# A change to a kernel

A Trainium2 kernel in raw Bass. Each change is traced through the code before it is run; then its result is given, and at the end why.

## The inputs

From the reference program:

~~~python
D_MODEL = 1024
BATCH = 1
SEQ = 256
DEPTH = 1
PLE_DIM = 256
MLA_HEADS = 8
MLA_NOPE_DIM = 64
MLA_ROPE_DIM = 32
MLA_V_DIM = 64
Q_LORA_RANK = 384
KV_LORA_RANK = 256
SB_HEADS = 8
SB_HEAD_DIM = 64
MLA_WIDTH = MLA_HEADS * MLA_V_DIM
SB_WIDTH = SB_HEADS * SB_HEAD_DIM
MIX_WIDTH = MLA_WIDTH + SB_WIDTH
IN_SPLITS = (Q_LORA_RANK,
             Q_LORA_RANK + KV_LORA_RANK,
             Q_LORA_RANK + KV_LORA_RANK + MLA_ROPE_DIM,
             Q_LORA_RANK + KV_LORA_RANK + MLA_ROPE_DIM + SB_WIDTH,
             Q_LORA_RANK + KV_LORA_RANK + MLA_ROPE_DIM + 2 * SB_WIDTH)
IN_COLS = Q_LORA_RANK + KV_LORA_RANK + MLA_ROPE_DIM + 3 * SB_WIDTH
ROPE_THETA = 10000.0
Q_BLOCK = 128
N_EXPERTS = 32
TOP_K = 4
D_FF = 1024
SWIGLU_LIMIT = 7.0
SWIGLU_ALPHA = 1.702
EXPERT_BLOCK = 128
RMS_EPS = 1e-6
MAX_POS_OFFSET = 4096
N_ATTN_HEADS = 8
HEAD_DIM = 64
D_ATTN = N_ATTN_HEADS * HEAD_DIM
MOBA_BLOCK = 256
MOBA_TOPK = 3
Q_CHUNK = 16
N_BUCKETS = 32
MAX_DISTANCE = 128
def setup_inputs(seed=0):
    out = dict(first_inputs(seed))
    for name, value in second_inputs(seed + 1).items():
        if name != "x":
            out[name + "_2"] = value
    return out
def setup_inputs(seed=0):
    import zlib
    import numpy as np
    out = dict(_drawn_inputs(seed))
    spreads = {}
    factors = {'b_gu': 8.0,
     'b_dn': 8.0,
     'g_ple': 6.768,
     'b_r_2': 23.438,
     'b_i_2': 8.0,
     'b_conv_ffn_2': 3.468}
    for name, (base, spread) in spreads.items():
        noise = np.random.default_rng([zlib.crc32(name.encode()), seed]).standard_normal(out[name].shape)
        drawn = base * np.exp(spread * noise) if base else spread * noise
        out[name] = __import__('jax').numpy.asarray(drawn.astype(out[name].dtype))
    for name, factor in factors.items():
        out[name] = (out[name] * factor).astype(out[name].dtype)
    return out
~~~

## The kernel

This version passes the check below. Parts that the changes do not touch are left out, as marked.

~~~python
import math
from contextlib import ExitStack
import numpy as np
import concourse.bass as bass
from concourse import mybir
F32 = mybir.dt.float32
F32R = mybir.dt.float32r
I32 = mybir.dt.int32
U32 = mybir.dt.uint32
ALU = mybir.AluOpType
ACT = mybir.ActivationFunctionType
AX = mybir.AxisListType
P = 128
T = 256
D = 1024
KD = D // P
NE = 32
# ... lines 18 to 34 left out
def bucket_table():
    oh = np.zeros((33, 512), np.float32)
# ... lines 37 to 42 left out
        oh[b, m] = 1.0
# ... lines 44 to 49 left out
        self.sem, self.base, n = sem, {}, 0
# ... lines 51 to 56 left out
class Steps:
    def __init__(self, sem):
        self.sem, self.n = sem, 0
    def up(self):
        self.n += 1
        return 1
    def now(self):
        return self.sem, self.n
class Banks:
# ... lines 66 to 68 left out
    def take(self, b=None):
        if b is None:
            b = self.next
            self.next = (b + 1) % 8
        self.uses[b] += 1
        return b, self.uses[b] - 1
    def takes(self, n):
        return [self.take() for _ in range(n)]
# ... lines 77 to 82 left out
def build_program(nc, I, out):
    ctx = ExitStack()
    with ctx:
        def sb(name, shape, dt=F32):
            return ctx.enter_context(nc.sbuf_tensor(name, shape, dt))
        def sem(name):
            return ctx.enter_context(nc.semaphore(name))
        def bc(ap, shape):
# ... lines 91 to 98 stand in the diff
        ident = sb("ident", [P, P])
        cols = sb("cols", [P, 272])
        msk = sb("msk", [P, 3, T])
        sm = sb("sm", [P, 320])
        wr = sb("wr", [P, KD, NE])
        gp = sb("gp", [P, KD])
        posi = sb("posi", [P, 2], I32)
        ps = ctx.enter_context(nc.psum_tensor("ps", [P, 8, 512], F32))
        skew = nc.dram_tensor("skew", [8, 16, 512], F32, kind="Internal").ap()
        def ar(off, *shape):
            n = int(np.prod(shape))
            v = arena[:, off:off + n]
            if len(shape) == 2:
                v = v.rearrange("p (a b) -> p a b", a=shape[0])
            elif len(shape) == 3:
                v = v.rearrange("p (a b c) -> p a b c", a=shape[0], b=shape[1])
            return v
# ... lines 116 to 123 left out
        gate = sm[:, 224:288].rearrange("p (t e) -> p t e", t=2)
# ... lines 125 to 154 left out
        S = [x.bitcast(F32) for x in Sr]
# ... lines 156 to 163 left out
        glu, lin, sig, actv = (ar(6144 + 512 * i, 512) for i in range(4))
# ... lines 165 to 169 left out
        i32, tri, mk, oh = ar(10368, NE), ar(10400, P), ar(10528, 2, NE), ar(10592, 2, 4, NE)
# ... lines 171 to 198 left out
        def vec(name, k):
            if name == "g_final":
                return I[name].rearrange("(k p) -> k p", p=P)
            return I[name].rearrange("a (k p) -> (a k) p", p=P)
# ... lines 203 to 211 left out
        stage_row(0, "w_conv_lru_2", I["w_conv_lru_2"].rearrange("a j (k p) -> (a j k) p", p=P), 16)
        stage_row(1, "w_conv_ffn_2", I["w_conv_ffn_2"][0, 0:2].rearrange("j (k p) -> (j k) p", p=P), 88)
        stage_row(2, "w_conv_ffn_2b", I["w_conv_ffn_2"][0, 2:3].rearrange("j (k p) -> (j k) p", p=P), 44)
        stage_row(2, "b_conv_ffn_2", vec("b_conv_ffn_2", 44), 44)
        n_staged = [sum(t == tile for t, _, _ in staged) for tile in range(4)]
        def col(name, k=0):
            tile, r = rows[name]
            c = col0[tile] + r + k
            return cols[:, c:c + 1]
# ... lines 221 to 230 stand in the diff
            turn["order"], turn["at"] = order, 0
        def load(src, n_cols, place=None, **shape):
            i = place
            if place is None:
                i = turn["order"][turn["at"] % len(turn["order"])]
                turn["at"] += 1
            dst = places[i][:, 0:n_cols]
            if shape:
                dst = dst.rearrange("p (a b) -> p a b", **shape)
            count[i] += 1
            loads.append((dst, src, i, sorted({held[j] for j in members[i] if j in held}), count[i]))
            held.update({j: len(loads) - 1 for j in members[i]})
            return len(loads) - 1
        def slot(n, a=None):
            v = places[loads[n][2]]
            return v if a is None else v[:, 0:a[0] * a[1]].rearrange("p (a b) -> p a b", a=a[0])
        def kload(src, k0, nk, c0, nc_):
            return load(src[k0 * P:(k0 + nk) * P, c0:c0 + nc_].rearrange("(k p) n -> p k n", p=P), nk * nc_, a=nk)
        def cload(src, c0):
            return load(src[:, c0:c0 + 256].rearrange("(k p) n -> p k n", p=P), 2048, a=KD)
        w_in, w_o = I["w_in"][0], I["w_o"][0]
# ... lines 252 to 254 left out
        L_uq = [kload(I["w_uq"][0], 0, 1, 0, 768), kload(I["w_uq"][0], 1, 2, 0, 768)]
        L_ukv = kload(I["w_ukv"][0], 0, 2, 0, 1024)
        L_o = {j: kload(w_o, 2 * j, 2, 0, 1024) for j in (2, 3, 0, 1)}
        L_gu, L_dn = {}, {}
        def gu_rows(x, m):
            c, i = m // 2, 2 * (m % 2)
            return I["w_gu"][0, x, 512 * c:512 * c + 512, :].rearrange("(p i) n -> p i n", i=4)[:, i:i + 2]
        def load_gu(x, k, place):
            L_gu.setdefault(x, {})[k] = load(gu_rows(x, k // 2)[:, k % 2], 2048, place=place)
        def load_gu_pair(x, m):
            n = load(gu_rows(x, m), 4096, a=2)
            L_gu.setdefault(x, {}).update({2 * m: n, 2 * m + 1: n})
        def dn_rows(x, c):
            return I["w_dn"][0, x, 512 * c:512 * c + 512, :].rearrange("(p i) n -> p i n", i=4)
        def load_dn(x):
            n = load(dn_rows(x, 0), 4096, a=4)
            if x < NE - 1:
# ... lines 272 to 286 stand in the diff
        for x in range(1, NE):
            for m in range(KD // 2 if x > 1 else 0):
# ... lines 289 to 297 stand in the diff
        L2_xr = [cload(w2, 1536 + 256 * j) for j in range(2)]
        L2_qk = [cload(w2, 256 * j) for j in range(4)]
        L2_gr = [cload(w2, 2048 + 256 * j) for j in range(2)]
        L2_v = [kload(w2, 4 * j, 4, 1024, 512) for j in range(2)]
        L2_o = [kload(I["w_out_2"][0], 2 * j, 2, 0, 1024) for j in (2, 3, 0, 1)]
        wup = I["w_up_2"][0]
        L2_up = [cload(wup, half * 2816 + i * 256) for i in range(11) for half in range(2)]
        L2_dn = [kload(I["w_down_2"][0], 2 * j, 2, 0, 1024) for j in range(11)]
        SPL = (L_qk + L_a + L_v + L_uq + [L_ukv] + [L_o[j] for j in (2, 3, 0, 1)] + L_pg + L2_xr + L2_qk + L2_gr + L2_v + L2_o
               + L2_up + L2_dn)
        order = {n: s for s, n in enumerate(SPL)}
        s_land = [sem(f"s_land{i}") for i in range(len(places))]
        BK = Banks([sem(f"s_full{b}") for b in range(8)], [sem(f"s_out{b}") for b in range(8)])
        full, taken = BK.full, BK.out
# ... lines 312 to 321 left out
        squares = Events(sem("s_squares"), attn=2, c=4, sb=2, mla=2, moe=2, ple=2, fin=4, mix=4, ffn=2, end=4)
        means = Events(sem("s_means"), attn=1, c=1, sb=1, mla=1, moe=2, ple=1, fin=2, mix=2, ffn=2, end=2)
        roots = Events(sem("s_roots"), attn=1, c=1, sb=1, mla=1, moe=2, ple=1, fin=2, mix=2, ffn=2, end=2)
        s_kT = sem("s_k_scaled")
        normed = Events(sem("s_normed"), attn=1, c=1, sb=1, mla=1, gates=1, fin=1, ffn=1)
        x_hi = Events(sem("s_x_hi"), attn=4, c=3, sb=2, mla=2, ple=4, fin=2, fin2=2, lru=4, aT=2, ffn=4)
# ... lines 328 to 334 left out
        s_qr, s_kh = sem("s_q_roped"), sem("s_k_heads")
        s_hi10, s_lo10 = sem("s_uq_hi"), sem("s_uq_lo")
        shift1, shift2 = sem("s_shift1"), sem("s_shift2")
        exps1, exps2 = sem("s_exps1"), sem("s_exps2")
# ... lines 339 to 345 stand in the diff
        s_used = sem("s_ring_used")
        s_glu, s_lin, s_sig, s_actv = sem("s_glu"), sem("s_lin"), sem("s_sig"), sem("s_actv")
        s_Sg = sem("s_sg")
        s_Ex = sem("s_one_hot")
# ... lines 350 to 362 left out
        take, takes = BK.take, BK.takes
        U_c3 = take()
# ... lines 365 to 388 left out
        U_pos = take()
        GB, LB, DB, TB = 4, 5, 6, 7
        U_gath = {(0, i): take(i) for i in range(4)}
        U_up, U_dn, U_turn, U_pT, U_gs = {}, {}, {}, {}, {}
        U_y, used_at = None, {}
        def plan_place(i):
            U_pT[i], U_gs[i] = take(TB), take(DB)
        def plan_down(x):
            U_dn[x] = take(DB)
        n_used = 0
        for x in range(NE):
            if x == 1 or x and x % 2 == 0:
                plan_place(x // 2)
            if x == 1:
                U_turn[0] = take(TB)
            if x in (2, 3):
# ... lines 405 to 411 stand in the diff
            if x == 0:
                continue
            plan_down(x - 1)
            for j in range(4):
                n_used += j < 3
                used_at[L_dn[x - 1][j]] = (s_used, n_used) if j < 3 else BK.filled(U_dn[x - 1])
            if x == 1:
                U_y = [[take(0), take(1)], [take(2), take(3)]]
            if x == MOST:
                U_most = take(TB)
            if x in (2, 3):
                U_gath[1, 2 * x - 3] = take(TB)
            if 4 <= x < NE - 4:
                U_gath[x // 4 + 1, x % 4] = take(TB)
            U_turn[x] = take(TB)
            if x == EMB - 1:
                U_pp0 = take(TB)
            if x == EMB:
                U_pp = [[take(TB) for _ in range(2)] for _ in range(2)]
# ... lines 431 to 487 left out
        def whole(use, n=512):
            return ps[:, use[0], 0:n]
# ... lines 490 to 500 left out
        def _(e):
# ... lines 502 to 505 left out
            for n, (dst, src, i, before, _) in enumerate(loads):
                if n == L_gu[OVX + 1][0]:
                    e.wait_ge(s_over, 1)
                    most = e.value_load(over, min_val=0, max_val=T)
                    with e.If(most >= CAP + 1):
                        e.wait_ge(*BK.filled(U_dn[OVX - 1]))
                        e.wait_ge(s_set, 1 + 2 * MORE)
                        with e.Fori(0, MORE * NE) as r:
                            e.dma_start(wgu_o.rearrange("p (c i) n -> p c i n", i=4), I["w_gu"][0, bass.ds(r % NE, 1), :, :].rearrange(
                                "a (c p i) n -> p (a c) i n", p=P, i=4)).then_inc(o_d, 16)
                            e.dma_start(bgo[0:1, :], I["b_gu"][0, bass.ds(r % NE, 1), :]).then_inc(o_d, 16)
                            e.wait_ge(o_p, r * 6 + 3)
                            e.dma_start(wdn_o, I["w_dn"][0, bass.ds(r % NE, 1), :, :].rearrange(
# ... lines 519 to 524 left out
                    pass
                elif i == 12:
                    e.wait_ge(s_blo, 2)
                elif i == 13:
# ... lines 529 to 535 stand in the diff
                if n == 0:
                    e.dma_start(dst[:, 0:4], src[:, 0:4]).then_inc(s_first, 16)
                    e.dma_start(dst[:, 4:8], src[:, 4:8]).then_inc(s_land[i], 16)
                    continue
                e.dma_start(dst, src).then_inc(s_land[i], 16)
# ... lines 541 to 549 left out
        def _(e):
# ... lines 551 to 566 left out
            for t in range(2):
                e.dma_start(posi[:, t:t + 1],
                            I["positions"][0, t * P:(t + 1) * P].rearrange("(p a) -> p a", a=1)).then_inc(s_pos, 16)
            e.dma_start(invf, bc(I["c_inv_freq"], [P, 16])).then_inc(s_inv, 16)
# ... lines 571 to 573 left out
            e.dma_start(brt, bc(I["b_router"], [P, 32])).then_inc(s_brt, 16)
            e.dma_start(oht, I["c_bucket"]).then_inc(s_oht, 16)
            e.wait_ge(s_rel0, 1)
            e.dma_start(rel[0:32, :], I["rel_bias_2"]).then_inc(s_rel, 16)
            e.dma_start(wr[:, :, :], I["w_router"][0].rearrange("(k p) e -> p k e", p=P)).then_inc(s_wr, 16)
# ... lines 579 to 581 left out
            for c in range(2):
                for part in range(2):
                    q = 64 * c + 32 * part
                    e.dma_start(braw[q:q + 32].rearrange("e (g n) -> e g n", g=2),
                                I["b_gu"][0].rearrange("e (g c n) -> e c g n", g=2, c=2)[:, c]).then_inc(s_bgu, 16)
# ... lines 587 to 599 left out
            e.dma_start(gp.rearrange("p (c i) -> p c i", i=4),
                        I["g_moe"].rearrange("a (c p i) -> p (a c) i", p=P, i=4)).then_inc(s_gp, 16)
            e.dma_start(bdn[0:NE, :], I["b_dn"][0]).then_inc(s_bdn, 16)
            e.wait_ge(*pool["eoh", 1])
            e.wait_ge(*BK.filled(U_o[1][1]))
            for x in range(NE):
                if x >= 2:
                    e.wait_ge(*BK.filled(U_up[x - 2][1]))
                e.tensor_copy(Ex[x % 2].rearrange("p (c s) -> p c s", c=2),
                              bc(Eoh[:, :, x:x + 1], [P, 2, CAP])).then_inc(s_Ex, 1)
                if x == 2:
                    e.dma_start(prow2, I["p"][0, 0].rearrange("(t p) d -> p t d", p=P)).then_inc(s_p, 16)
            e.wait_ge(*BK.filled(U_dn[NE - 1]))
            e.dma_start(gfin, bc(I["g_final"].rearrange("(a d) -> a d", a=1), [P, D])).then_inc(s_gfin, 16)
# ... lines 614 to 631 left out
            e.dma_start(gmix, bc(I["g_post_mix_2"], [P, D])).then_inc(s_gmix, 16)
            e.dma_start(gffn, bc(I["g_post_ffn_2"], [P, D])).then_inc(s_gffn, 16)
# ... lines 634 to 644 left out
        def _(e):
# ... lines 646 to 699 left out
            for i in range(2):
                e.wait_ge(s_below, 1 + i)
                e.activation(l_two[i], l_two[i], ACT.Exp).then_inc(own.sem, own.up())
# ... lines 703 to 731 left out
            for t in range(2):
                e.wait_ge(*BK.filled(U_v[t]))
                e.activation(vs[:, t, :], whole(U_v[t]), ACT.Copy, scale=r0[:, t:t + 1]).then_inc(taken[U_v[t][0]], 1)
# ... lines 735 to 758 left out
            for g, x in enumerate(U_wl):
                e.wait_ge(*BK.filled(x))
                e.activation(Z[:, g * 512:(g + 1) * 512], whole(x), ACT.Copy).then_inc(taken[x[0]], 1)
# ... lines 762 to 765 left out
            for g in (1, 3, 5):
                e.wait_ge(*BK.filled(U_wm[g]))
                e.activation(PT[:, g * 512:(g + 1) * 512], whole(U_wm[g]), ACT.Copy).then_inc(taken[U_wm[g][0]], 1)
# ... lines 769 to 786 left out
            e.activation(uTp[:, 0, :], whole(U_uT[0][0]), ACT.Copy).then_inc(taken[U_uT[0][0][0]], 1)
            def rows_hi(t, c):
                e.wait_ge(s_scale, t + 1)
                e.activation(uhi[:, t, c].rearrange("q (i p) -> q i p", i=4), by_rows(h[:, t, c]), ACT.Copy,
                             scale=rs[:, t:t + 1]).then_inc(s_uhi, 1)
# ... lines 792 to 795 left out
            e.activation(uTp[:, 2, :], whole(U_uT[1][0]), ACT.Copy).then_inc(taken[U_uT[1][0][0]], 1)
# ... lines 797 to 801 left out
            def gather(j, i):
                x = U_gath[j, i]
                if j >= 2:
                    e.wait_ge(*BK.filled(U_up[4 * j - 5][1]))
                e.wait_ge(*BK.filled(x))
                for a in range(2):
                    y = e.activation(xg[j % 2][:, 2 * i + a, :], ps[:, x[0], a * 256:(a + 1) * 256], ACT.Copy,
                                     scale=gp[:, 2 * i + a:2 * i + a + 1])
                y.then_inc(taken[x[0]], 1)
            def turn(x):
# ... lines 812 to 816 left out
            def gates(x):
                e.wait_ge(s_glu, x + 1)
                e.activation(sig, glu, ACT.Sigmoid, scale=1.702).then_inc(s_sig, 1)
            def place(i):
# ... lines 821 to 830 left out
            def more_rounds():
                with e.If(most >= CAP + 1):
                    e.wait_ge(s_set, 1 + 2 * MORE)
                    with e.Fori(0, MORE * NE) as r:
# ... lines 835 to 841 left out
                        e.activation(sig, glu, ACT.Sigmoid, scale=1.702).then_inc(o_a, 1)
# ... lines 843 to 846 left out
            e.wait_ge(s_gp, 16)
# ... lines 848 to 852 left out
            for x in range(1, NE):
# ... lines 854 to 866 left out
                if x == 2:
                    lam = cols[:, col0[0] + rows["lam_2"][1]:col0[0] + rows["lam_2"][1] + 4]
                    e.activation(lam0, lam, ACT.Abs).then_inc(own.sem, own.up())
                    e.wait_ge(*own.now())
                    e.activation(lam0, lam0, ACT.Exp, scale=-1.0).then_inc(own.sem, own.up())
# ... lines 872 to 959 left out
            for t in range(2):
                e.wait_ge(*BK.filled(U_v2[t]))
                e.activation(v2[:, t, :], whole(U_v2[t]), ACT.Copy, scale=rs[:, t:t + 1]).then_inc(taken[U_v2[t][0]], 1)
# ... lines 963 to 965 left out
            for c in range(4):
                e.wait_ge(s_lru, c + 1)
                e.activation(X[:, 0, 4 + c, :], xr[:, c, :], ACT.Copy).then_inc(x_hi.sem, 1)
            split(31)
            split(32)
            for k in (0, 2):
                e.wait_ge(*BK.filled(U_aT[k // 2]))
                e.activation(X[:, 0, k:k + 2, :], in_two(U_aT[k // 2]), ACT.Copy).then_inc(x_hi.sem, 1)
# ... lines 974 to 1006 left out
            def inner(k):
# ... lines 1008 to 1014 left out
                e.activation(X[:, 0, k % 8, :], fT[:, k, :], ACT.Copy).then_inc(s_fhi, 1)
# ... lines 1016 to 1045 left out
        def _(e):
            own = Steps(dve_own)
            def step(x):
                x.then_inc(own.sem, own.up())
# ... lines 1050 to 1076 left out
            def columns_in(tile, use, event):
                e.wait_ge(*BK.filled(use))
                n = used[tile]
                e.tensor_copy(cols[:, col0[tile]:col0[tile] + n], whole(use, n)).then_inc(taken[use[0]], 1)
# ... lines 1081 to 1119 left out
            e.tensor_scalar(ak, ak, -1.0, math.pi / 2, ALU.mult, ALU.add).then_inc(angle.sem, 1)
            e.wait_ge(*BK.filled(U_rs))
            e.tensor_copy(rsb1, whole(U_rs, T)).then_inc(taken[U_rs[0]], 1)
# ... lines 1123 to 1144 left out
            for tile in range(3):
                e.wait_ge(*BK.filled(U_c[tile]))
                n = used[tile]
                e.tensor_copy(cols[:, col0[tile]:col0[tile] + n], whole(U_c[tile], n)).then_inc(taken[U_c[tile][0]], 1)
# ... lines 1149 to 1156 left out
            for par in range(2):
                x = U_z0[par]
                e.wait_ge(*BK.filled(x))
                e.scalar_tensor_tensor(out=Z0[:, 4 * par:4 * par + 4, :], in0=in_four(x), scalar=rqs[:, 0:1],
                                       in1=bc(msk[:, 1, P:T].unsqueeze(1), [P, 4, P]), op0=ALU.mult,
                                       op1=ALU.add).then_inc(taken[x[0]], 1)
            minus_abs(Z[:, 0:1024], L[:, 0:1024], U_z0)
            for par in range(2):
                for i in range(2):
                    x = U_z1[par][i]
                    e.wait_ge(*BK.filled(x))
                    e.scalar_tensor_tensor(out=Z1[:, 4 * par + 2 * i:4 * par + 2 * i + 2, :], in0=in_two(x), scalar=rqs[:, 1:2],
                                           in1=bc(msk[:, 1, :].unsqueeze(1), [P, 2, T]), op0=ALU.mult,
                                           op1=ALU.add).then_inc(taken[x[0]], 1)
# ... lines 1171 to 1185 left out
            def stick_end(i, ready):
                z, l_, lh, n = stick_parts(i)
                e.wait_ge(*ready)
                e.tensor_tensor(l_, l_, z, ALU.add).then_inc(sticks, 1)
            def stick_end_pairs(a, ready):
                e.wait_ge(*ready)
                e.tensor_tensor(pairs_of(L1, a), pairs_of(L1, a), pairs_of(Z1, a), ALU.add).then_inc(sticks, 1)
# ... lines 1193 to 1246 left out
            for j, x in enumerate(U_m0):
                e.wait_ge(*BK.filled(x))
                e.scalar_tensor_tensor(out=S0[:, 4 * j:4 * j + 4, :], in0=in_four(x), scalar=MLS,
                                       in1=bc(msk[:, 0, P:T].unsqueeze(1), [P, 4, P]), op0=ALU.mult,
                                       op1=ALU.add).then_inc(taken[x[0]], 1)
            summed = stick_scans(1, (2, 3, 6, 7), above)
            stick_end_pairs(1, summed)
            for j, x in enumerate(U_m1):
                e.wait_ge(*BK.filled(x))
                e.scalar_tensor_tensor(out=S1[:, 2 * j:2 * j + 2, :], in0=in_two(x), scalar=MLS,
                                       in1=bc(msk[:, 0, :].unsqueeze(1), [P, 2, T]), op0=ALU.mult,
                                       op1=ALU.add).then_inc(taken[x[0]], 1)
# ... lines 1259 to 1268 left out
            for t in range(2):
                e.wait_ge(*BK.filled(U_so[t]))
                e.tensor_copy(sbh[:, t, :], whole(U_so[t])).then_inc(taken[U_so[t][0]], 1)
# ... lines 1272 to 1274 left out
            for g in (0, 2, 4):
                e.wait_ge(*BK.filled(U_wm[g]))
                e.tensor_copy(PT[:, g * 512:(g + 1) * 512], whole(U_wm[g])).then_inc(taken[U_wm[g][0]], 1)
# ... lines 1278 to 1306 left out
            def add_o(t, n):
# ... lines 1308 to 1310 left out
                e.tensor_tensor(hs, hs, whole(x), ALU.add).then_inc(taken[x[0]], 1)
            def turned_out(t):
                x = U_uT[t][1]
                e.wait_ge(*BK.filled(x))
                e.tensor_copy(uTp[:, 2 * t + 1, :], whole(x)).then_inc(taken[x[0]], 1)
            def scaled(t):
                e.wait_ge(*roots["moe", t])
                e.reciprocal(rs[:, t:t + 1], rs[:, t:t + 1]).then_inc(s_scale, 1)
                e.wait_ge(s_scale, t + 1)
            def rows_lo(t, c, n):
                e.wait_ge(s_uhi, n)
                e.scalar_tensor_tensor(out=ulo[:, t, c].rearrange("q (i p) -> q i p", i=4), in0=by_rows(h[:, t, c]),
                                       scalar=rs[:, t:t + 1], in1=uhi[:, t, c].bitcast(F32).rearrange("q (i p) -> q i p", i=4),
                                       op0=ALU.mult, op1=ALU.subtract).then_inc(s_ulo, 1)
# ... lines 1325 to 1336 left out
            for t in range(2):
# ... lines 1338 to 1340 left out
                e.scalar_tensor_tensor(out=lg[:, t, :], in0=whole(U_l[t], NE), scalar=rs[:, t:t + 1], in1=brt, op0=ALU.mult,
                                       op1=ALU.add).then_inc(taken[U_l[t][0]], 1)
# ... lines 1343 to 1349 left out
                step(e.tensor_tensor(oh[:, t], bc(i32.unsqueeze(1), [P, 4, NE]), bc(f8[:, t, 0:4].unsqueeze(2), [P, 4, NE]),
                                     ALU.is_equal))
                e.wait_ge(*own.now())
                e.tensor_reduce(mk[:, t, :], oh[:, t].rearrange("p j e -> p e j"), AX.X, ALU.add).then_inc(s_mk, 1)
# ... lines 1354 to 1360 left out
            def gates_in():
                e.tensor_tensor(e8, v8[:, :, 0:4], bc(v8[:, :, 0:1], [P, 2, 4]), ALU.subtract).then_inc(s_topd, 1)
                e.wait_ge(s_tope, 1)
                step(e.tensor_reduce(z8, e8, AX.X, ALU.add))
                e.wait_ge(*own.now())
                step(e.reciprocal(z8, z8))
                e.wait_ge(*own.now())
                step(e.tensor_tensor(e8, e8, bc(z8.unsqueeze(2), [P, 2, 4]), ALU.mult))
# ... lines 1369 to 1375 stand in the diff
                    e.wait_ge(*BK.filled(U_gath[j - 2, 3]))
                e.tensor_tensor(Sr[j % 2], bc(iota.unsqueeze(1).unsqueeze(1), [P, 2, 4, CAP]),
                                bc(posm[:, :, c].unsqueeze(3), [P, 2, 4, CAP]), ALU.is_equal).then_inc(s_sel, 1)
            def gates(x):
                gb, lb = U_up[x]
# ... lines 1381 to 1392 stand in the diff
                    e.wait_ge(*BK.filled(U_turn[x - 1]))
                e.tensor_tensor(actv.rearrange("q (i p) -> q i p", i=4), by_rows(lin), by_rows(sig), ALU.mult).then_inc(s_actv, 1)
            def rows_of(i):
                c = slice(2 * (i % 2), 2 * (i % 2) + 2)
# ... lines 1397 to 1406 left out
            def down(x):
                e.wait_ge(s_yhi, x + 1)
                e.scalar_tensor_tensor(out=ylo[x % 2], in0=ps[:, DB, :], scalar=gs[:, x:x + 1], in1=yhi[x % 2].bitcast(F32), op0=ALU.mult,
                                       op1=ALU.subtract).then_inc(taken[DB], 1)
# ... lines 1411 to 1416 stand in the diff
                        e.tensor_scalar(tb[:, :, c], posm, -float(CAP * (r + 1)), None, ALU.add).then_inc(s_set, 1)
                        e.tensor_copy(gt[:, :, c], gate).then_inc(s_set, 1)
                    e.wait_ge(s_set, 1 + 2 * MORE)
                    with e.Fori(0, MORE * NE) as r:
# ... lines 1421 to 1427 left out
                        for i, x in enumerate((tb, gt)):
# ... lines 1429 to 1433 left out
                        e.tensor_scalar(glu, ps[:, GB, :], 7.0, None, ALU.min).then_inc(o_v, 1)
                        e.tensor_scalar(lin, ps[:, LB, :], 7.0, -7.0, ALU.min, ALU.max).then_inc(o_v, 1)
                        e.wait_ge(o_v, r * 14 + 12)
                        e.scalar_tensor_tensor(out=lin, in0=lin, scalar=1.0, in1=glu, op0=ALU.add, op1=ALU.mult).then_inc(o_v, 1)
# ... lines 1438 to 1449 left out
            for x in range(1, NE):
# ... lines 1451 to 1463 left out
                if x == MOST:
                    e.tensor_reduce(m1, sm[:, 160:224], AX.X, ALU.max).then_inc(s_m1, 1)
                    e.wait_ge(*BK.filled(U_most))
                    e.tensor_reduce(sm[0:1, 297:298], ps[0:1, TB, 0:P], AX.X, ALU.max).then_inc(taken[TB], 1)
# ... lines 1468 to 1482 left out
            for c in range(2):
                for t in range(2):
# ... lines 1485 to 1487 left out
                    e.tensor_tensor(hs, hs, whole(x), ALU.add).then_inc(taken[x[0]], 1)
# ... lines 1489 to 1497 left out
            def gate_half(n):
                c = slice(n * 512, (n + 1) * 512)
                for t in range(2):
# ... lines 1501 to 1503 left out
                    e.tensor_tensor(h[:, t, c], h[:, t, c], u[:, t, c], ALU.add).then_inc(hsum.sem, 1)
# ... lines 1505 to 1513 left out
            e.tensor_scalar(r1, ss[:, 0:2], 1.0 / D, EPS, ALU.mult, ALU.add).then_inc(means.sem, 1)
# ... lines 1515 to 1523 left out
            e.tensor_scalar(r2, r2, 1.0 / D, EPS, ALU.mult, ALU.add).then_inc(means.sem, 1)
# ... lines 1525 to 1538 left out
            e.tensor_copy(rsb, whole(U_rsb, T)).then_inc(taken[U_rsb[0]], 1)
            e.wait_ge(*BK.emptied(U_rsb))
            for m in range(2):
                e.wait_ge(*BK.filled(U_xr[m]))
                e.tensor_tensor(xr[:, m, :], whole(U_xr[m], T), rsb, ALU.mult).then_inc(taken[U_xr[m][0]], 1)
# ... lines 1544 to 1572 left out
            for par in range(2):
                x = U_t0[par]
                e.wait_ge(*BK.filled(x))
                e.scalar_tensor_tensor(out=T0[:, 4 * par:4 * par + 4, :], in0=in_four(x), scalar=rqs[:, 0:1], in1=B0v[:, par],
                                       op0=ALU.mult, op1=ALU.add).then_inc(taken[x[0]], 1)
# ... lines 1578 to 1582 left out
            for par in range(2):
                for i in range(2):
                    x = U_t1[par][i]
                    e.wait_ge(*BK.filled(x))
                    e.scalar_tensor_tensor(out=T1[:, 4 * par + 2 * i:4 * par + 2 * i + 2, :], in0=in_two(x),
                                           scalar=rqs[:, 1:2], in1=B1v[:, par, 2 * i:2 * i + 2], op0=ALU.mult,
                                           op1=ALU.add).then_inc(taken[x[0]], 1)
            e.wait_ge(*lru["av2", 0])
            e.scalar_tensor_tensor(out=tv, in0=rg, scalar=1.0, in1=tv, op0=ALU.add, op1=ALU.mult).then_inc(s_var, 1)
# ... lines 1592 to 1611 left out
            for g, x in enumerate(U_w2):
                e.wait_ge(*BK.filled(x))
                e.tensor_copy(PT3[:, g * 512:(g + 1) * 512], whole(x)).then_inc(taken[x[0]], 1)
# ... lines 1615 to 1644 left out
            def mean_rows(name, t, uses, gb):
# ... lines 1646 to 1650 left out
                e.tensor_scalar(r, r, 1.0 / D, EPS, ALU.mult, ALU.add).then_inc(means.sem, 1)
                gained(name, t, 1, uses, gb)
            def add_rows(t, n, uses):
                x = uses[t][n]
                c = slice(n * 512, (n + 1) * 512)
                e.scalar_tensor_tensor(out=h[:, t, c], in0=u[:, t, c], scalar=rs[:, t:t + 1], in1=h[:, t, c], op0=ALU.mult,
                                       op1=ALU.add).then_inc(taken[x[0]], 1)
            def mean_h(t):
                e.wait_ge(*squares["ffn", t])
                e.tensor_scalar(rs[:, 2 + t:3 + t], ss[:, t:t + 1], 1.0 / D, EPS, ALU.mult, ALU.add).then_inc(means.sem, 1)
# ... lines 1661 to 1696 left out
            for i in range(11):
                for half in range(2):
                    for m in range(2):
# ... lines 1700 to 1712 left out
                        e.scalar_tensor_tensor(out=y[:, 2:], in0=ps[:, x[0], 0:T - 2], scalar=col("w_conv_ffn_2", c),
                                               in1=y[:, 2:], op0=ALU.mult, op1=ALU.add).then_inc(taken[x[0]], 1)
# ... lines 1715 to 1731 left out
        def _(e):
# ... lines 1733 to 1823 left out
            e.transpose(whole(U_c3, 8), stage[0:8, 3, :], ident[0:8, 0:8]).then_inc(full[U_c3[0]], 1)
# ... lines 1825 to 1848 left out
            for tile in range(3):
# ... lines 1850 to 1852 left out
                e.transpose(whole(U_c[tile], n), stage[0:n, tile, :], ident[0:n, 0:n]).then_inc(full[U_c[tile][0]], 1)
# ... lines 1854 to 1976 left out
            def sticks_turned():
                e.wait_ge(*normed["sb", 0])
# ... lines 1979 to 2024 left out
            def gather(j, i):
                x = U_gath[j, i]
                claim(x)
                e.wait_ge(s_sel, j + 1)
                e.wait_ge(s_ulo, 2 if i < 2 else 4)
                for a in range(2):
                    k = 2 * i + a
                    for part in (uhi, ulo):
                        for t in range(2):
                            y = e.matmul(ps[:, x[0], a * 256:(a + 1) * 256], part[:, t, k * P:(k + 1) * P], Sr[j % 2][:, t],
                                         start=part is uhi and t == 0, stop=part is ulo and t == 1)
                y.then_inc(full[x[0]], 1)
            def up(x):
                xs, c0 = xg[(x // 4) % 2], (x % 4) * CAP
                if x:
                    bias(x)
                    for i in (range(4) if x >= 4 else (2, 3) if x >= 2 else ()):
# ... lines 2042 to 2047 stand in the diff
                    if x == 1 and k == 5:
                        turn(0)
                    if x in (2, 3) and k == 4:
                        gather(1, 2 * x - 4)
                    if x == BDN and k == 4:
                        claim(U_gT)
                        for t in range(2):
                            y = e.transpose(ps[0:NE, TB, t * P:(t + 1) * P], gate[:, t, :], ident[:, :])
                        y.then_inc(full[TB], 1)
                    n = L_gu[x][k]
                    w = slot(n)
                    if len(members[loads[n][2]]) == 2:
                        w = w[:, 2048 * (k % 2):2048 * (k % 2) + 2048]
                    e.wait_ge(s_land[loads[n][2]], 16 * loads[n][4])
                    for half, use in enumerate(U_up[x]):
                        for c in range(2):
                            y = e.matmul(ps[c * 64:c * 64 + 64, use[0], :], xs[:, k, c0:c0 + CAP],
                                         w[:, half * D + c * 512:half * D + (c + 1) * 512], start=False, stop=k == KD - 1)
                        if k == KD - 1:
                            y.then_inc(full[use[0]], 1)
                    if k < KD - 1:
                        y.then_inc(s_used, 1)
            def turn(x):
# ... lines 2071 to 2075 left out
            def place(i):
                claim(U_pT[i])
                e.wait_ge(s_Sg, i + 1)
                for j in range(2):
                    for t in range(2):
                        y = e.transpose(ps[:, TB, j * T + t * P:j * T + (t + 1) * P], Sg[:, t, j].rearrange("p c s -> p (c s)"),
# ... lines 2082 to 2087 stand in the diff
                                     gate[:, t, 2 * i + j:2 * i + j + 1], start=t == 0, stop=t == 1)
                y.then_inc(full[DB], 1)
            def down(x):
                claim(U_dn[x])
                e.wait_ge(*BK.emptied(U_turn[x]))
                for kk in range(KD):
                    n = L_dn[x][kk // 2]
                    i = kk % 2 if x == NE - 1 and kk >= 4 else kk % 4
                    w = slot(n, (2 if x == NE - 1 and kk >= 4 else 4, D))[:, i]
# ... lines 2097 to 2104 left out
                    elif kk % 2:
# ... lines 2106 to 2122 left out
            def more_rounds():
                with e.If(most >= CAP + 1):
                    e.wait_ge(*BK.emptied(U_turn[OVX]))
                    e.wait_ge(s_set, 1 + 2 * MORE)
                    with e.Fori(0, MORE * NE) as r:
# ... lines 2128 to 2139 left out
                        for half, bank in ((0, GB), (1, LB)):
                            for c in range(2):
                                w0 = half * D + c * 512
# ... lines 2143 to 2158 left out
                        y.then_inc(o_p, 1)
                        e.wait_ge(o_a, r * 12 + 12)
                        for t in range(2):
                            for c in range(2):
# ... lines 2163 to 2169 stand in the diff
                if x % 2 == 0:
                    place(x // 2)
                up(x)
                down(x - 1)
# ... lines 2174 to 2177 left out
                if x in (2, 3):
                    gather(1, 2 * x - 3)
                if 4 <= x < NE - 4:
                    gather(x // 4 + 1, x % 4)
                turn(x)
# ... lines 2183 to 2201 left out
                if x == EMB:
                    w = slot(L_pp, (2, D))
                    e.wait_ge(*BK.emptied(U_pp0))
                    e.wait_ge(s_land[loads[L_pp][2]], 16 * loads[L_pp][4])
# ... lines 2206 to 2294 left out
            for i in range(22):
# ... lines 2296 to 2299 left out
                for m in range(2):
                    x = U_cv[2 * i + m]
                    claim(x)
                    if i == 21 and m:
                        for k in range(7):
                            columns_in(34 + i, m, whole(x, T), (k,)).then_inc(s_xfree, 1)
                        columns_in(34 + i, m, whole(x, T), (7,)).then_inc(full[x[0]], 1)
                        continue
                    columns_in(34 + i, m, whole(x, T)).then_inc(full[x[0]], 1)
# ... lines 2309 to 2347 left out
~~~

## The check

Each version is built for the chip and then run in the instruction-level simulator with its race detector on. The run must end, and the outputs must be finite and agree with the reference within bounds. A version can fail by a data race, a semaphore race, a deadlock, NaN or inf, wrong values, a read of memory that it has not written, or a refusal by the build. The simulator fills memory that was never written with NaN and refuses most reads of bytes that still belong to an earlier tile. The race detector takes semaphore waits and drains, with what follows from them, as order. Queue order serves between TensorE's matmuls and transposes, except in the row-tile case below; on another engine it does not order a compute instruction's write after an earlier compute instruction's read, whatever the distance. It also counts as data races, when nothing orders them, two engines on one PSUM bank and 32-partition quadrant, reads included; two matmuls from different row tiles of one tiling mode into one bank and quadrant; and two Pool instructions in which different Q7 cores both read or both write the same 16 partitions, the cores being counted from each operand's start partition. A wait on an engine's compute instruction covers its earlier compute instructions. Most reads of SBUF or PSUM bytes last written under another tensor's name are refused, padding included.

## Change 1, to the kernel above

~~~diff
--- before.py
+++ after.py
@@ -91,8 +91,8 @@
             return ap.broadcast_to(shape)
         ring = sb("ring", [P, NSLOT, SLOTW])
         h = sb("h", [P, 2, D])
-        u = sb("u", [P, 2, D])
-        arena = sb("arena", [P, 18432])
+        arena = sb("arena", [P, 20480])
+        u = arena[:, 18432:20480].rearrange("p (t d) -> p t d", t=2)
         W = sb("W", [P, 2, 2, SLOTW], F32R)
         X = sb("X", [P, 2, KD, T], F32R)
         xin = (X[:, 0], X[:, 1])
@@ -221,10 +221,10 @@
         places = [ring[:, i, :] for i in range(NSLOT)] + [ar(12288 + 2048 * i, 2048) for i in range(3)] + [ar(0, 2048)]
         places += [ar(4096, 2048), ar(6144, 2048), ar(8192, 2048), u[:, :, :].rearrange("p t d -> p (t d)")]
         members = {i: (i,) for i in range(len(places))}
-        for i, v in enumerate([ring[:, 2 * j:2 * j + 2, :].rearrange("p a n -> p (a n)") for j in range(4)] + [ar(12288, 4096)]):
-            members[len(places)] = (2 * i, 2 * i + 1)
+        for i, v in enumerate([ring[:, 2 * j:2 * j + 2, :].rearrange("p a n -> p (a n)") for j in range(4)] + [ar(12288, 4096), ar(16384, 4096)]):
+            members[len(places)] = (2 * i, 2 * i + 1) if i < 5 else (10, 15)
             places.append(v)
-        PAIRS = [16, 17, 20, 18, 19]
+        PAIRS = [16, 17, 20, 18, 21, 19]
         loads, count, held = [], [0] * len(places), {}
         turn = {"order": list(range(NSLOT)), "at": 0}
         def take_turns(order):
@@ -272,15 +272,14 @@
                 m = load(dn_rows(x, 1), 4096, a=4)
                 L_dn[x] = [n, n, m, m]
             else:
-                L_dn[x] = [n, n] + [load(dn_rows(x, 1)[:, 2 * j:2 * j + 2], 2048, place=(10, 15)[j], a=2) for j in range(2)]
+                L_dn[x] = [n, n] + [load(dn_rows(x, 1)[:, 2 * j:2 * j + 2], 2048, a=2) for j in range(2)]
         take_turns(PAIRS)
         for m in range(3):
             load_gu_pair(0, m)
-        load_gu(1, 0, 10)
-        load_gu(1, 1, 11)
+        load_gu(1, 6, 11)
+        load_gu_pair(1, 0)
         load_gu(0, 6, 13)
         load_gu_pair(1, 1)
-        load_gu(1, 6, 15)
         load_gu_pair(1, 2)
         load_gu(1, 7, 12)
         load_gu(0, 7, 14)
@@ -289,9 +288,9 @@
                 load_gu_pair(x, m)
             load_dn(x - 1)
             if x == EMB:
-                L_pp = load(I["w_ple_proj"][0].rearrange("(k p) n -> p k n", p=P), 2048, place=10, a=2)
+                L_pp = load(I["w_ple_proj"][0].rearrange("(k p) n -> p k n", p=P), 2048, a=2)
         load_dn(NE - 1)
-        first = turn["at"] % 5
+        first = turn["at"] % len(PAIRS)
         take_turns([i for j in PAIRS[first:] + PAIRS[:first] for i in members[j] if i < NSLOT])
         L_pg = [kload(I["w_ple_gate"][0], 4 * (j % 2), 4, 512 * (j // 2), 512) for j in range(4)]
         w2 = I["w_in_2"][0]
@@ -339,7 +338,7 @@
         hsum = Events(sem("s_h"), ple=4)
         s_y = sem("s_y")
         s_topd, s_tope = sem("s_top_shifted"), sem("s_top_exps")
-        s_gp, s_scale, s_uhi, s_ulo = sem("d_gp"), sem("s_moe_scale"), sem("s_rows_hi"), sem("s_rows_lo")
+        s_gate, s_gp, s_scale, s_uhi, s_ulo = sem("s_gates"), sem("d_gp"), sem("s_moe_scale"), sem("s_rows_hi"), sem("s_rows_lo")
         s_mk, s_sel, s_wg = sem("s_mask"), sem("s_sel"), sem("s_router_weights")
         s_uT = [sem("s_uT_dve"), sem("s_uT_act")]
         s_m1 = sem("s_most")
@@ -405,7 +404,7 @@
                 U_gath[1, 2 * x - 4] = take(TB)
             if x == BDN:
                 U_gT = take(TB)
-            U_up[x] = (take(GB), take(LB))
+            U_up[x] = (take(0), take(1)) if x == 1 else (take(GB), take(LB))
             for k in range(KD):
                 n_used += k < KD - 1
                 used_at[L_gu[x][k]] = (s_used, n_used) if k < KD - 1 else BK.filled(U_up[x][1])
@@ -529,7 +528,7 @@
                     e.wait_ge(*BK.filled(U_mo[1]))
                 elif i == 14:
                     e.wait_ge(*BK.filled(U_l[1]))
-                elif i == 15:
+                elif i == 21:
                     e.wait_ge(*BK.filled(U_mT[1]))
                 elif i >= NSLOT:
                     e.wait_ge(*BK.filled(U_so[1]))
@@ -1369,7 +1368,7 @@
                 e.wait_ge(*own.now())
                 step(e.tensor_tensor(oh, oh, bc(e8.unsqueeze(3), [P, 2, 4, NE]), ALU.mult))
                 e.wait_ge(*own.now())
-                e.tensor_reduce(gate, oh.rearrange("p t j e -> p t e j"), AX.X, ALU.add).then_inc(own.sem, own.up())
+                e.tensor_reduce(gate, oh.rearrange("p t j e -> p t e j"), AX.X, ALU.add).then_inc(s_gate, 1)
             def select(j):
                 c = slice(4 * j, 4 * j + 4)
                 if j >= 2:
@@ -1381,12 +1380,12 @@
                 if x:
                     e.wait_ge(s_actv, x)
                 e.wait_ge(*BK.filled(gb))
-                e.tensor_scalar(glu, ps[:, GB, :], 7.0, None, ALU.min).then_inc(s_glu, 1)
+                e.tensor_scalar(glu, whole(gb), 7.0, None, ALU.min).then_inc(s_glu, 1)
                 e.wait_ge(*BK.filled(lb))
-                e.tensor_scalar(lin, ps[:, LB, :], 7.0, -7.0, ALU.min, ALU.max).then_inc(taken[LB], 1)
+                e.tensor_scalar(lin, whole(lb), 7.0, -7.0, ALU.min, ALU.max).then_inc(taken[lb[0]], 1)
                 e.wait_ge(*BK.emptied(lb))
                 e.wait_ge(s_glu, x + 1)
-                e.scalar_tensor_tensor(out=lin, in0=lin, scalar=1.0, in1=glu, op0=ALU.add, op1=ALU.mult).then_inc(taken[GB], 1)
+                e.scalar_tensor_tensor(out=lin, in0=lin, scalar=1.0, in1=glu, op0=ALU.add, op1=ALU.mult).then_inc(taken[gb[0]], 1)
                 e.wait_ge(*BK.emptied(gb))
                 e.wait_ge(s_sig, x + 1)
                 if x:
@@ -1411,6 +1410,7 @@
             def more_rounds():
                 with e.If(most >= CAP + 1):
                     e.wait_ge(*BK.filled(U_dn[OVX - 1]))
+                    e.wait_ge(s_gate, 1)
                     e.memset(bgo, 0.0).then_inc(s_set, 1)
                     for r in range(MORE):
                         c = slice(r * NE, (r + 1) * NE)
@@ -2042,6 +2042,8 @@
                         e.wait_ge(*BK.emptied(U_gath[x // 4, i]))
                 for k in range(KD):
                     if x == 0 and k % 2 == 0:
+                        if k in (2, 4):
+                            gather(0, k // 2 + 1)
                         e.wait_ge(*BK.emptied(U_gath[0, k // 2]))
                     if x == 1 and k == 2:
                         place(0)
@@ -2082,6 +2084,7 @@
                                         ident[:, :])
                 y.then_inc(full[TB], 1)
                 claim(U_gs[i])
+                e.wait_ge(s_gate, 1)
                 for j in range(2):
                     for t in range(2):
                         y = e.matmul(ps[:, DB, j:j + 1], Sg[:, t, j].rearrange("p c s -> p (c s)"),
@@ -2163,7 +2166,7 @@
                                 y = e.matmul(ps[:, U_y[t][c][0], :], GTo[c * 64:c * 64 + 64, t * P:(t + 1) * P],
                                              yb[0][c * 64:c * 64 + 64, :], start=False, stop=False)
                         y.then_inc(o_p, 1)
-            for i in range(4):
+            for i in range(2):
                 gather(0, i)
             up(0)
             for x in range(1, NE):
~~~

### Trace

1. The diff, hunk by hunk.
- `u` becomes a view, arena words 18432:20480; `arena` grows from 18432 to 20480 words.
- New pair place 21 = `ar(16384, 4096)`, members (10, 15); `PAIRS` gets six entries.
- The last expert's two half loads of `w_dn`, and `L_pp`, lose their fixed places and take turns.
- Expert 1 loads: k=0,1 as one pair load, k=6 into place 11.
- `first` is taken modulo 6.
- New semaphore `s_gate`.
- `U_up[1]` takes PSUM banks 0 and 1, not GB and LB.
- The SP wait on `U_mT[1]` moves from place 15 to place 21.
- The `gate` reduce increments `s_gate`, not `own`.
- VectorE `gates` reads `whole(gb)`, `whole(lb)` and increments `taken` of those banks.
- Waits on `s_gate` in VectorE `more_rounds` and TensorE `place`.
- `gather(0, 2)` and `gather(0, 3)` move inside `up(0)` at k=2 and k=4.

2. Space and names. `arena` gains 2048 words and the tensor `u` of 2 x 1024 words goes: the total is unchanged. All accesses of `u` now run under the name `arena`. Pairs start at index 16 and singles number NSLOT + 8, so NSLOT = 8. Places 8, 9, 10 are 12288, 14336, 16384; place 15 is `u` at 18432. Place 21 covers 16384:20480, exactly places 10 and 15, matching `(10, 15)`.

3. Turn counter. `take_turns(PAIRS)` sets `at` to 0. Opening loads: expert 0 pairs at 0,1,2 go to 16, 17, 20. `load_gu_pair(1, 0)` at 3 goes to 18, `(1, 1)` at 4 to 21, `(1, 2)` at 5 to 19. `load_dn(0)` takes 6, 7 (16, 17). For x >= 2 each trip takes 4 + 2 = 6 turns: x=2 puts gu into 20, 18, 21, 19 and dn(1) into 16, 17, and the phase repeats until `L_pp` adds one turn at EMB. Every k of expert 1 is loaded: 0 to 5 by pairs, 6 in place 11, 7 in place 12. In `up`, `len(members[...]) == 2` selects the half by `k % 2`; for the singles 11 and 12 the whole place is read. The indices agree.

4. Reuse of slots. Can a load wait on a consumer that needs a later load? `load` lists in `before` the last holders of its members. With six places in turn, a load follows the one six turns earlier. `dn(0)` in 16 follows expert 0 pair 0, used in `up(0)`. Expert 2 pair 2 in 21 follows expert 1 pair 1, used in `up(1)`, which precedes `up(2)`. Expert x pair 0 follows expert x-1 pair 0. After `L_pp` the distance is still six loads in issue order, each consumed earlier on TensorE than the new load's use; the first load after... `L_pp` itself is consumed at `x == EMB` after `turn(x)`, and its place is next taken six turns later by dn(EMB)'s second load, needed in `down(EMB)` during trip EMB+1. No cycle appears. The lines that wait on `before`, and the release of `L_pp`, are left out.

5. `used_at` for the new pair (1, 0). The loop over k overwrites `used_at[L_gu[x][k]]`, so the pair keeps the value of k=1, its last reader. In that loop the count `n_used` still rises by 7 per expert, equal to the `s_used` increments at `k < KD - 1`.

6. First write of place 21. It overwrites old place 10 and `u`. The old guard for place 10 was `U_so[1]` filled, for `u` it was `U_mT[1]` filled. The new load waits for `U_mT[1]`. Does that cover `U_so[1]`? SP runs its waits in order, and the earlier loads into 20 and 11 fall to `elif i >= NSLOT` and wait on `U_so[1]`; `load_gu(0, 6, 13)` waits on `U_mo[1]` before it. Both guards are behind SP when place 21 is issued. Place 11 keeps its own guard.

7. Half loads in pair places. `load(..., 2048, a=2)` writes `places[i][:, 0:2048]` as 2 x 1024; `down` reads `slot(n, (2, D))[:, kk % 2]` for `kk >= 4`, the same first 2048 words, and `slot(L_pp, (2, D))` likewise. No unwritten half is read. After `load_dn(NE - 1)` the new order keeps members below 8, so 20 and 21 drop out and eight ring slots remain. Total turns: 8 + 30 x 6 + 1 + 3 = 192, so `first` = 0. The last three loads, at 189, 190, 191, land in 18, 21, 19. So a half of dn(31) lies in place 10's words, as it did before, and `u` is no longer used by it. The last full write of place 21, at 184, is consumed before `down(31)` ends.

8. Banks 0 and 1 for `U_up[1]`. `U_gath[0, 0]` and `[0, 1]` hold them first; `up(0)` waits `BK.emptied(U_gath[0, k // 2])` at k=0 and 2, before `bias(1)` is issued. `U_y` takes banks 0 to 3 later in the same planning trip, so its claim needs the release of `U_up[1]`, which `gates(1)` gives through `taken[lb[0]]` and `taken[gb[0]]`. On GB and LB the uses become x = 0, 2, 3, ...; one `full` and one `taken` increment each, so counts match. `taken[gb]` is incremented by the `scalar_tensor_tensor` after `wait_ge(s_glu, x + 1)`, so the read of the bank is finished. `bias` and `claim` are left out.

9. `s_gate`. It is incremented once and waited for at 1; no second increment can meet the wait. `own.up()` is dropped together with its increment, so `own.now()` stays in step. Readers of `gate`: the matmul in `place` now waits directly; the transpose at `x == BDN` comes later on TensorE than `place(0)` at x=1, k=2 only if BDN's k=4 follows it, which holds for any BDN >= 1; the copy into `gt` has its new wait. A removed `own` step could also have guarded a later VectorE write of `oh` (10592 on); the printed lines show none. The call site of `gates_in` is left out; its printed waits are `s_tope` and `own` only, which do not depend on `place`.

10. Moved gathers. `gather(0, 2)` is issued at k=2 and awaited at k=4; `gather(0, 3)` at k=4, awaited at k=6. They write banks 2 and 3 while the groups of `up(0)` are open in banks 4 and 5. The Trainium skill, PSUM — Partial Sum Buffer, states that a starting matmul clears the written bits only in its own bank, so those sums survive. The wait `s_ulo >= 4` now comes later than k=0,1 of `up(0)`, which read `xg` columns 0 to 1 drained at k=0's wait. ScalarE still drains in order 0 to 3, each after `BK.filled`.

11. Weighing. No printed line shows a fault: space is equal, the counts agree, the turn order has no cycle. The riskiest new access is the DMA into place 21 over `u` and place 10, first closed by `elif i == 21: e.wait_ge(*BK.filled(U_mT[1]))` with the earlier SP waits. A race on `u` or in banks 0 and 1 through omitted lines remains possible. The version is expected to pass.

Verdict before the run: it passes the check (chance of passing: 66 in 100).

### Result

The version passed the check. It also gave the right result on a Trainium2 chip.

## Why change 1 passed

A near version failed with a data race:

~~~text
RaceCondition: Single-core race (core 0)
READ(sm) without proper synchronization with prior op WRITE(sm) which is DVE instruction #202, but this READ is only synchronized with DVE instructions through #196.
Prior Instruction I-2549 : DVE TensorReduce wait:S[s_dve_own]>=66 out=[dt.float32@sm_set+224:[[320, 128], [1, 64]]] in=[dt.float32@arena_set+10592:[[20480, 128], [128, 2], [1, 32], [32, 4]]] op=AluOpType.add axis=AxisListType.X  update:S[s_dve_own]++1
[cut]
~~~

From that version to this one:

~~~diff
--- before.py
+++ after.py
@@ -339,5 +339,5 @@
         s_y = sem("s_y")
         s_topd, s_tope = sem("s_top_shifted"), sem("s_top_exps")
-        s_gp, s_scale, s_uhi, s_ulo = sem("d_gp"), sem("s_moe_scale"), sem("s_rows_hi"), sem("s_rows_lo")
+        s_gate, s_gp, s_scale, s_uhi, s_ulo = sem("s_gates"), sem("d_gp"), sem("s_moe_scale"), sem("s_rows_hi"), sem("s_rows_lo")
         s_mk, s_sel, s_wg = sem("s_mask"), sem("s_sel"), sem("s_router_weights")
         s_uT = [sem("s_uT_dve"), sem("s_uT_act")]
@@ -1369,5 +1369,5 @@
                 step(e.tensor_tensor(oh, oh, bc(e8.unsqueeze(3), [P, 2, 4, NE]), ALU.mult))
                 e.wait_ge(*own.now())
-                e.tensor_reduce(gate, oh.rearrange("p t j e -> p t e j"), AX.X, ALU.add).then_inc(own.sem, own.up())
+                e.tensor_reduce(gate, oh.rearrange("p t j e -> p t e j"), AX.X, ALU.add).then_inc(s_gate, 1)
             def select(j):
                 c = slice(4 * j, 4 * j + 4)
@@ -1411,4 +1411,5 @@
                 with e.If(most >= CAP + 1):
                     e.wait_ge(*BK.filled(U_dn[OVX - 1]))
+                    e.wait_ge(s_gate, 1)
                     e.memset(bgo, 0.0).then_inc(s_set, 1)
                     for r in range(MORE):
@@ -2084,4 +2085,5 @@
                 y.then_inc(full[TB], 1)
                 claim(U_gs[i])
+                e.wait_ge(s_gate, 1)
                 for j in range(2):
                     for t in range(2):
~~~

The most exposed place is `gate`, `sm[:, 224:288]`, written by the last `tensor_reduce` of `gates_in` on VectorE. Its printed readers are the matmul in `place`, the transpose at `x == BDN`, and the copy into `gt` in `more_rounds`.

In the near version that reduce still incremented `own.sem`. The message names it: I-2549, a TensorReduce into `sm_set+224`, 64 elements, from `arena_set+10592` (`oh`), DVE instruction #202, while the reader was synchronized only through #196. The reader is cut from the message. It is likely the matmul in `place(0)`, issued at `x == 1 and k == 2`.

The rule is the message's: a read needs synchronization, here a wait, that reaches the write. Here the reduce increments `s_gate`, and `e.wait_ge(s_gate, 1)` stands before the `gate` matmuls; later TensorE readers follow that wait. VectorE's `more_rounds` has its own wait.

The kernel before the change had the same reduce without `s_gate`. There `claim(U_pT[i])` and `claim(U_gs[i])` are followed by the matmul with no printed wait on `gate`. The order likely came through a VectorE release that TensorE awaited, such as `taken[GB]` of `gates(0)` when expert 1 still claimed GB and LB; moving `U_up[1]` to banks 0 and 1 would remove it. `bias` is left out.

The trace in hindsight. Step 9 decided it: it named `place` as a reader of `gate` and the new direct wait, the line whose absence raced in the near version. Step 11 ranked the DMA into place 21 as riskiest, and step 8 did not ask which order left with the claim on GB and LB.

Step 4, "Expert x pair 0 follows expert x-1 pair 0", fails at x=2: turn 8 lands in 20, last taken at turn 2 by expert 0 pair 2.

Steps 4, 6, 8 and 9 rested on left-out lines (`before` waits, `bias`, `claim`, the `gates_in` call). The simulator run settles the doubts about `u` and banks 0 and 1 for the check.

To carry over. When a change moves a PSUM use to other banks or reorders TensorE work in raw Bass, list the cross-engine reads that may have been ordered only by the old bank's release, and check that each, like the read of `gate` in `place`, has a wait that reaches its writer.
